# A change to a kernel

A Trainium2 kernel in Tile. Each change is traced through the code before it is run; then its result is given, and at the end why.

## The inputs

From the reference program:

~~~python
D_MODEL = 1024
BATCH = 1
SEQ = 512
DEPTH = 2
GRID_W = 64
CTX_LEN = 256
N_AB_LAYERS = (DEPTH + 1) // 2
N_C_LAYERS = DEPTH // 2
RW_HEADS = 8
RW_HEAD_DIM = 64
RW_DIM = RW_HEADS * RW_HEAD_DIM
DECAY_LORA = 64
ICLR_LORA = 64
GATE_LORA = 128
RW_COLS = 3 * RW_DIM + 2 * DECAY_LORA + 2 * ICLR_LORA + GATE_LORA
RW_SPLITS = (RW_DIM, 2 * RW_DIM, 3 * RW_DIM, 3 * RW_DIM + DECAY_LORA, 3 * RW_DIM + 2 * DECAY_LORA,
             3 * RW_DIM + 2 * DECAY_LORA + ICLR_LORA, 3 * RW_DIM + 2 * DECAY_LORA + 2 * ICLR_LORA)
LN_X_EPS = 64e-5
MLA_HEADS = 8
MLA_NOPE = 64
MLA_ROPE = 32
MLA_V = 64
MLA_QK = MLA_NOPE + MLA_ROPE
MLA_Q_RANK = 384
MLA_KV_RANK = 256
MLA_COLS = MLA_Q_RANK + MLA_KV_RANK + MLA_ROPE
AB_IN = RW_COLS + MLA_COLS
AB_OUT = RW_DIM + MLA_HEADS * MLA_V
GQA_HEADS = 16
GQA_KV_HEADS = 4
GQA_HEAD_DIM = 64
GQA_IN = (GQA_HEADS + 2 * GQA_KV_HEADS) * GQA_HEAD_DIM
N_EXPERTS = 16
N_GROUPS = 4
EXPERTS_PER_GROUP = N_EXPERTS // N_GROUPS
TOP_K = 2
~~~

The reference program's inputs, by name, type and shape:

~~~text
x: float32 [1, 512, 1024]
c: float32 [1, 1024]
ctx: float32 [1, 256, 1024]
c_ctx: float32 [1024]
ada_w: float32 [2, 1024, 6144]
ada_b: float32 [2, 6144]
norm1_g: float32 [2, 1024]
norm2_g: float32 [2, 1024]
ab_w_in: float32 [1, 1024, 2592]
ab_w_out: float32 [1, 1024, 1024]
rw_mu: float32 [1, 1920]
rw_w0: float32 [1, 2, 512]
rw_w2: float32 [1, 2, 64, 512]
rw_a0: float32 [1, 2, 512]
rw_a2: float32 [1, 2, 64, 512]
rw_k_k: float32 [1, 512]
rw_k_a: float32 [1, 512]
rw_r_k: float32 [1, 8, 64]
rw_g2: float32 [1, 128, 512]
rw_ln_w: float32 [1, 512]
rw_ln_b: float32 [1, 512]
mla_g_qa: float32 [1, 384]
mla_w_q_up: float32 [1, 384, 768]
mla_g_kva: float32 [1, 256]
mla_w_kv_up: float32 [1, 256, 1024]
mla_g_q: float32 [1, 96]
mla_g_k: float32 [1, 96]
gqa_w_in: float32 [1, 1024, 1536]
gqa_w_out: float32 [1, 1024, 1024]
gqa_g_q: float32 [1, 64]
gqa_g_k: float32 [1, 64]
router_w: float32 [1024, 16]
router_b: float32 [16]
moe_w_gate: float32 [2, 16, 1024, 256]
moe_w_up: float32 [2, 16, 1024, 256]
moe_w_down: float32 [2, 16, 256, 1024]
shared_w_gate: float32 [2, 1024, 256]
shared_w_up: float32 [2, 1024, 256]
shared_w_down: float32 [2, 256, 1024]
~~~

## The kernel

This version passes the check below. Parts that the changes do not touch are left out, as marked.

~~~python
import numpy as np
from contextlib import ExitStack, nullcontext
import concourse.bass as bass
import concourse.tile as tile
from concourse import mybir
F32=mybir.dt.float32; F32R=mybir.dt.float32r; I32=mybir.dt.int32
AF=mybir.ActivationFunctionType; ALU=mybir.AluOpType
PSUM=bass.MemoryType.PSUM; DRAM=bass.MemoryType.DRAM; SEG=[0]; CAP=1.4; PARTS=('ma', 'ga')
FI={9:(0,1),10:(3,4)}; TL=((2,),(5,))
CDEC=float(np.exp(np.float64(-0.5)))
def vw(ap, dims, off=0):
    return bass.AP(tensor=ap.tensor, offset=ap.offset+off, ap=[list(ap.ap[0])]+[list(d) for d in dims])
class Plan:
# ... lines 14 to 25 left out
        def tile(self,shape,dt,**k):
            t=self.pool.tile(shape,dt,**k)
            key=(id(self),k.get('tag') or k['name']); R=self.plan.slots.setdefault(key,[]); R.append(Plan.tid(t)); n=k.get('bufs',self.bufs)
            if len(R)>n: self.plan.prev[R[-1]]=R[-1-n]
            return t
    def __init__(self,tc,nc):
        self.tc,self.nc,self.on,self.slots,self.prev,self.pools=tc,nc,False,{},{},[]
# ... lines 33 to 36 left out
    def pool(self,p,bufs=1): self.pools.append(Plan.Pool(self,p,bufs)); return self.pools[-1]
# ... lines 38 to 48 left out
        ps,pn=x.ap[0]; ps=max(ps,1); p0=x.offset//ps; f0=x.offset%ps
# ... lines 50 to 53 left out
    def keep(self,eng,m,f,a,k):
# ... lines 55 to 62 left out
        for x,w in [(x,False) for x in ins]+[(x,True) for x in outs]:
# ... lines 64 to 67 left out
            R=self.acc.setdefault(nm,[])
# ... lines 69 to 121 left out
    def stop(self):
        self.on=False; ops=self.ops; N=len(ops)
# ... lines 124 to 138 left out
        while st:
# ... lines 140 to 151 left out
        while done<len(G):
            for e in self.ENG:
                while free[e]<=now and ready[e]:
# ... lines 155 to 163 left out
            nx=[]
            if fut: nx.append(fut[0][0])
            while wake and wake[0]<=now: heapq.heappop(wake)
            if wake: nx.append(wake[0])
            if not nx: break
            now=max(now,min(nx))
            while fut and fut[0][0]<=now:
# ... lines 171 to 182 left out
def rsqrt(nc,sp,x,n,scale,eps,name,bufs=2,e=None):
    e=e or nc.vector
    v=sp.tile([128,n],F32,name=name+"v",bufs=bufs); y=sp.tile([128,n],F32,name=name+"y",bufs=bufs); t=sp.tile([128,n],F32,name=name+"t",bufs=bufs)
    nc.vector.tensor_scalar(v,x,scale,eps,op0=ALU.mult,op1=ALU.add)
    nc.vector.tensor_scalar(y.bitcast(I32),v.bitcast(I32),1,None,op0=ALU.logical_shift_right)
    nc.vector.tensor_scalar(y.bitcast(I32),y.bitcast(I32),-1,MAGIC,op0=ALU.mult,op1=ALU.add)
    for _ in range(3):
        e.tensor_tensor(t,y,y,ALU.mult)
        if e is nc.gpsimd:
            e.tensor_tensor(t,t,v,ALU.mult); e.tensor_scalar(t,t,-0.5,1.5,op0=ALU.mult,op1=ALU.add); e.tensor_tensor(y,t,y,ALU.mult)
        else:
            e.scalar_tensor_tensor(t,t,-0.5,v,op0=ALU.mult,op1=ALU.mult); e.scalar_tensor_tensor(y,t,1.5,y,op0=ALU.add,op1=ALU.mult)
    return y
def rwkv(tc, nc, K, y, bon, sa):
    ident=K['ident']; W=6; NS=4; sp=pp=None; psum=None; last=[None]
# ... lines 198 to 200 left out
    def big(nm): return psum(nm) if pp is None else pp.tile([128,4,128],F32,tag="big",name=nm,bufs=4)
    def both(nm,tag,n): return pp.tile([128,2,4,64],F32,tag=tag,name=nm,bufs=n)
# ... lines 203 to 205 left out
    def ring(nm,sh,n):
        R=RG.setdefault(nm,[[],0]); i=R[1]%n; R[1]+=1
# ... lines 208 to 219 left out
    def prep(w,d):
        sp=sa; pre=U_.setdefault(w,[])
# ... lines 222 to 227 left out
        a=T4("a"); lora=((K['w2'],K['tw1'],K['w0h'],sg,d,big("psw")),(K['a2'],K['a1'],K['a0h'],a,1-d,big("psa")))
        for hp in range(4):
            for wt,x,_,_,g,ps in lora: nc.tensor.matmul(ps[:,hp,:],lhsT=wt[64*g:64*g+64,hp*128:(hp+1)*128],rhs=x[64*g:64*g+64,t0:t0+128],start=True,stop=True)
        for _,_,bias,o,_,ps in lora:
# ... lines 232 to 317 left out
                V.tensor_reduce(vw(Ts,[[16,n],[1,n]],o+16*n),t3,mybir.AxisListType.X,ALU.add)
            yield
        for ci in range(2):
            nc.sync.dma_start(blocks(TR[ci]),Ts[HS[ci]])
            for h,hs in enumerate(HS):
                nc.sync.dma_start(TQ[ci][hs,0:4],half(TR[ci],h,0,4)); nc.sync.dma_start(TP[ci][hs,4:8],half(TR[ci],h,4,4))
        yield
    def tmat(w,ci):
        Ad=U_[w,ci][0]; P,Q=TP[ci],TQ[ci]; f=lambda t: t.rearrange("p a b -> p (a b)")
        Aoff=sp.tile([128,2,4,2,64],F32,name="Aoff",bufs=1); ZZ=Aoff.rearrange("p d a b t -> p (d a b t)").rearrange("p (i d a t) -> p i d a t",i=2,d=2,a=4)
        for d in range(2): nc.vector.tensor_tensor(Aoff[:,d],vw(Ad[:,d],[[64,4],[0,2],[1,64]]),vw(K['moff'][d],[[0,4],[64,2],[1,64]]),ALU.mult)
        nc.vector.transpose(f(P[:,0:4]),f(Q[:,0:4])); nc.vector.transpose(f(Q[:,4:8]),f(P[:,4:8]))
        psG=bigm("psG")
        for d in range(2): mm(psG[:,d],lambda h,hp: Aoff[:,d,hp,h,:],lambda h,hp: Q[:,4*d+hp,:])
        L=Lb[0]
        for h,hs in enumerate(HS): nc.scalar.copy(L[hs,:,:,h],psG[hs])
        z=lambda d,hp: P[:,4*d+hp,:]; T=Tb[ci]; td=P.rearrange("p (d h) t -> p d h t",d=2)
        yield
        for i in range(3):
            psX=bigm("psX")
            for d in range(2): mm(psX[:,d],lambda h,hp: L[:,d,hp,h,:],lambda h,hp: z(d,hp))
            if i<2:
                Z=ZZ[:,i]; nc.vector.tensor_tensor(Z,psX,td,ALU.add); z=lambda d,hp,Z=Z: Z[:,d,hp,:]
                yield
            else:
                for h,hs in enumerate(HS): nc.vector.tensor_tensor(T[hs,:,:,h],psX[hs],td[hs],ALU.add)
        yield
    def chain(w,ci):
        _,rb,bkt=U_.pop((w,ci)); su=U_.pop((w,ci,'S')); T=Tb[ci]; pre=U_[w]
        nxs=U_.get((w+ci,1-ci,'S')); cs=[chunk(w,d,ci) for d in range(2)]
        if w+ci==0:
            for h,hs in enumerate(HS): nc.vector.memset(su[hs,:,h,0],0.0)
        psX=chm("cX")
        for d in range(2): mm(psX[:,d],lambda h,hp: pre[d][1][:,cs[d],h,hp,:],lambda h,hp: su[:,d,h,0,hp,:])
        X=sp.tile([128,2,4,64],F32,name="X",bufs=1); nc.scalar.copy(X,psX)
        yield
        psU=chm("cU")
        for d in range(2): mm(psU[:,d],lambda h,hp: T[:,d,hp,h,:],lambda h,hp: X[:,d,hp,:])
        for h,hs in enumerate(HS): nc.scalar.copy(su[hs,:,h,1],psU[hs])
        yield
        if nxs is not None:
            psS=chm("cS")
            for d in range(2):
                for hp in range(4):
                    for h,hs in enumerate(HS):
                        nc.tensor.matmul(psS[hs,d,hp,:],lhsT=bkt[:,d,hp,64*h:64*h+64],rhs=su[:,d,h,1,hp,:],start=True,stop=False,skip_group_check=True)
                        nc.tensor.matmul(psS[hs,d,hp,:],lhsT=ident[:,hs],rhs=su[:,d,h,0,hp,:],start=False,stop=True,skip_group_check=True)
            for h,hs in enumerate(HS):
                if ci==0: nc.scalar.copy(nxs[hs,:,h,0],psS[hs])
                else:
                    for d in range(2): nc.vector.tensor_tensor(nxs[hs,d,h,0],psS[hs,d],vw(U_[w+1][d][3][hs],[[1,4],[0,64]]),ALU.mult)
        psY=chm("cY")
        for h,hs in enumerate(HS):
            for i in range(8): d,hp=divmod(i,4); nc.tensor.matmul(psY[hs,d,hp,:],lhsT=su[hs,d,h,0,hp,:],rhs=pre[d][1][hs,cs[d],2,hp,:],start=i==0,stop=False,skip_group_check=True)
            for i in range(8): d,hp=divmod(i,4); hy=nc.tensor.matmul(psY[hs,d,hp,:],lhsT=su[:,d,h,1,hp,:],rhs=rb[:,d,h,hp,:],start=False,stop=True,skip_group_check=True)
        for d in range(2): addy(psY[:,d],win(w,d)*2+cs[d])
        if w+1<W: vload(w+1,ci)
        yield
    def steps(j):
        w,ci=divmod(j,2)
        u=units(w,ci)
        if ci==0:
            yield next(u); yield next(u)
            yield from prep(w,1)
            yield from u
        elif w+1<W:
            yield next(u); yield next(u)
            yield from prep(w+1,0)
            yield from u
        else: yield from u
    def rwout(w,room):
        t0=128*w; s=slice(t0,t0+128)
        yv=vw(y,[[768,4],[1,128]],t0); w4=lambda t: vw(t,[[128,4],[1,128]])
        (d,sq,v,bv),ps_,sp=room()
        g2,sel2,lnw,lnb=[K[n] for n in ('g2','sel2','lnw','lnb')]
        nc.sync.dma_start(w4(v),vw(K['vD'],[[768,4],[1,128]],t0))
        sg=sp.tile([128,128],F32,name="sgw",bufs=2); nc.sync.dma_start(sg,K['sgd'][:,s])
        ps=ps_("rm"); nc.tensor.matmul(ps,lhsT=K['bo64'],rhs=yv,start=True,stop=True)
        nc.vector.tensor_tensor(w4(d),yv,w4(ps),ALU.subtract)
        nc.scalar.activation(sq,d,AF.Square)
# ... lines 398 to 404 stand in the diff
        yield
        for q in range(4): nc.scalar.activation(d[:,128*q:128*q+128],d[:,128*q:128*q+128],AF.Identity,scale=lnw[:,q:q+1],bias=lnb[:,q:q+1])
        ps=ps_("rb")
        for q in range(4): nc.tensor.matmul(ps[:,128*q:128*q+128],lhsT=sel2[:,128*q:128*q+128],rhs=bon[:,s],start=True,stop=True)
        nc.vector.tensor_tensor(bv,ps,v,ALU.mult)
        nc.gpsimd.tensor_tensor(d,d,bv,ALU.add)
        yield
        ps=ps_("rg")
        for q in range(4): nc.tensor.matmul(ps[:,128*q:128*q+128],lhsT=g2[:,128*q:128*q+128],rhs=sg,start=True,stop=True)
        nc.vector.tensor_tensor(yv,w4(d),w4(ps),ALU.mult)
        yield
    def spare():
        A,B=[ring("BK",None,2).rearrange("p a b c d -> p (a b c d)") for _ in range(2)]
        return (A[:,0:512],A[:,512:1024],B[:,0:512],B[:,512:1024]),lambda nm: big(nm).rearrange("p a b -> p (a b)"),sp
    def outs(ws,room):
        for w in ws: yield from rwout(w,room)
    def tail(room): return merge(*[outs(ws,room) for ws in TL])
    def then(*gs):
        for g in gs: yield from g
    def thread():
        N=2*W
        vload(0,0); vload(0,1)
        yield from merge(tmat(0,0),then(prep(1,0),steps(2)))
        for j in range(N):
            g=[chain(*divmod(j,2))]
            if j+1<N: g.append(then(*([tinv(j//2+1)] if j%2 else []),tmat(*divmod(j+1,2))))
            if j+3<N: g.append(steps(j+3))
            if j in FI: g.append(outs(FI[j],spare))
            yield from merge(*g[::-1])
    def early(ps):
        nonlocal psum
        psum=ps; lm=sa.tile([128,256],F32,name="lm"); LM.append(lm); l3=lm.rearrange("p (a b) -> p a b",a=16)
        nc.gpsimd.memset(lm,1.0); nc.gpsimd.affine_select(l3,l3,[[1,16],[-1,16]],ALU.is_ge,0.0,base=0,channel_multiplier=0)
        TP.append(sa.tile([128,8,64],F32,name="TP0")); nc.gpsimd.memset(TP[0],0.0)
        for i in range(2):
            TR.append(K['dp'].tile([64,16,129],F32,name=f"tdr{i}"))
            for h,hs in enumerate(HS): nc.sync.dma_start(half(TR[i],h,0,8),TP[0][hs])
        TQ.append(sa.tile([128,8,64],F32,name="TQ0")); TP.append(sa.tile([128,8,64],F32,name="TP1")); TQ.append(sa.tile([128,8,64],F32,name="TQ1"))
        yield from then(prep(0,0),prep(0,1),units(0,0),units(0,1),tinv(0))
    def body(s,p):
        nonlocal sp,pp
        sp,pp=s,p
        for L,nm,n in ((Lb,"L",1),(Tb,"T",2)): L.extend(sp.tile([128,2,4,2,64],F32,name=f"{nm}{len(L)}") for _ in range(n))
        for t in Lb+Tb: nc.gpsimd.memset(t,0.0)
        return thread(),tail
    return early,body
def merge(*gs):
    live=[[g,1.0,0.0] if not isinstance(g,tuple) else [g[0],float(g[1]),0.0] for g in gs]
    while live:
        t=min(live,key=lambda x: x[2])
        SEG[0]+=1
        try: next(t[0]); t[2]+=1.0/t[1]
        except StopIteration: live.remove(t)
        yield
def run_all(g):
    for _ in g: pass
class Lazy(dict):
    def __missing__(self,k):
        self[k]=self.make[k](); return self[k]
def masks():
    out={}
    idx=np.arange(64); s=idx[:,None]; t=idx[None,:]
    for d in range(2):
        st=(s<t) if d==0 else (s>t); inc=(s<=t) if d==0 else (s>=t)
        off=st&((s//16)!=(t//16))
        b=np.zeros((2,64,2,64),np.float32)
        for h in range(2): b[h,:,h,:]=off
        out[f'moff{d}']=b.reshape(128,128)
        for n,m in (('mstr',st),('minc',inc)): out[f'{n}{d}']=np.concatenate([m,m],0).astype(np.float32)
    out['ident']=np.eye(128,dtype=np.float32)
    sm=np.ones((128,260),np.float32); sm[:,::65]=0; out['smask']=sm
    return out
EPS=1e-6
def pack_front(I):
    f=np.float32
    A=lambda x: np.ascontiguousarray(x,dtype=f)
    o={}
    o['xin']=A(np.concatenate([I['ctx'][0],I['x'][0]],0))
    c2=np.stack([I['c_ctx'],I['c'][0]],-1)
    cc=np.zeros((128,8,32),f); cc[:,:,:2]=c2.reshape(8,128,2).transpose(1,0,2)
    o['cT']=cc.reshape(128,256)
    o['ada_w']=A(I['ada_w'].reshape(2,8,128,3,4,2,256).transpose(0,3,2,1,5,4,6).reshape(2,3,128,8,2048))
    b=I['ada_b'].reshape(2,3,4,512); bb=np.zeros((2,3,128,512),f)
    for g in range(4):
        for c in range(2): bb[:,:,32*g+c]=b[:,:,g]
    o['ada_b']=bb
    w=I['ab_w_in'][0]; sw=lambda v,n: np.concatenate([v[...,:n],v[...,n+64:n+128],v[...,n:n+64],v[...,n+128:]],-1); w=sw(w,1664)
    o['w_rw']=A(w[:,:1920].reshape(8,128,15,128).transpose(2,1,0,3))
    o['w_mla']=A(w[:,1920:].reshape(8,128,2,336).transpose(2,1,0,3))
    fm=lambda v: np.asarray(v,f).reshape(-1,128).T
    par=[('n1g',fm(I['norm1_g'])),('n2g',fm(I['norm2_g'])),('mu',fm(sw(np.asarray(I['rw_mu'][0]),1664))),('w0',fm(I['rw_w0'][0])),('a0',fm(I['rw_a0'][0])),
         ('kk',fm(I['rw_k_k'][0])),('ka',fm(I['rw_k_a'][0])),('rk',fm(I['rw_r_k'][0])),('lnw',fm(I['rw_ln_w'][0])),('lnb',fm(I['rw_ln_b'][0])),
         ('gqa',fm(I['mla_g_qa'][0])),('gkva',fm(I['mla_g_kva'][0]))]
    off=0; PO={}
    for n,a in par: PO[n]=(off,a.shape[1]); off+=a.shape[1]
    o['par']=A(np.concatenate([a for _,a in par],1))
    o['w2']=A(I['rw_w2'][0].reshape(128,512)); o['a2']=A(I['rw_a2'][0][::-1].reshape(128,512))
    o['g2']=A(I['rw_g2'][0])
    s2=np.zeros((128,4,128),f)
    for q in range(4):
        for par in range(2): s2[32*q+par,q,par*64:par*64+64]=1
    o['sel2']=s2.reshape(128,512)
    return o
PAR=[('n1g',16),('n2g',16),('mu',15),('w0',8),('a0',8),('kk',4),('ka',4),('rk',4),('lnw',4),('lnb',4),('gqa',3),('gkva',2)]
PO={}; _o=0
for _n,_c in PAR: PO[_n]=(_o,_c); _o+=_c
NPAR=_o
def consts():
    m=masks(); cols=[]
    for n in ('ident','moff0','moff1','mstr0','mstr1','minc0','minc1','smask'): cols.append(m[n])
    bo=np.zeros((128,128),np.float32); bo[:64,:64]=1; bo[64:,64:]=1; cols.append(bo)
    hs=np.zeros((128,32),np.float32)
    for h in range(2): hs[64*h:64*h+64,h]=1
    cols.append(hs)
    return np.concatenate(cols,1)
CO={}; _o=0
for _n,_c in (('ident',128),('moff0',128),('moff1',128),('mstr0',64),('mstr1',64),('minc0',64),('minc1',64),('smask',260),('bones',128),('hsel',32)): CO[_n]=(_o,_c); _o+=_c
NCST=_o
def split(nc, hi, lo, src, e1, e2):
    e1(hi,src)
    return e2(lo,src,hi.bitcast(F32),ALU.subtract)
class Kn: pass
def setup(tc,nc,K,gp,D):
    ct=gp.tile([128,8,32],F32,name="ct"); nc.scalar.dma_start(ct.rearrange("p a b -> p (a b)"),D['cT'])
    K.sc=gp.tile([128,8,32],F32,name="sct")
    nc.scalar.activation(K.sc,ct,AF.Silu)
    cst=gp.tile([128,NCST],F32,name="cst"); nc.gpsimd.dma_start(cst,D['cst'])
    K.c={n:cst[:,o:o+c] for n,(o,c) in CO.items()}
    par=gp.tile([128,NPAR],F32,name="par"); nc.gpsimd.dma_start(par,D['par'])
    K.p={n:par[:,o:o+c] for n,(o,c) in PO.items()}
    K.ident=K.c['ident']
    K.eps=gp.tile([128,4],F32,name="epst")
    for i,v in enumerate((1e-6,1e-12,64e-5,0.0)): nc.vector.memset(K.eps[:,i:i+1],v)
    K.fm=[gp.tile([128,48,2],F32,name=f"fm{l}") for l in range(2)]
    K.ms=gp.tile([128,6,4],F32,name="ms"); K.rq=gp.tile([128,6,2],F32,name="rq")
    K.AB={}
def ada(tc,nc,K,l,groups,D,ring,pp,sp):
    for g in groups:
        ps=pp()
        for k in range(8):
            w=ring([128,2048],"adaw"); ld=nc.sync.dma_start(w,D['ada_w'][l,g,:,k,:])
            for q in range(4):
                    nc.tensor.matmul(ps[32*q:32*q+32,:],lhsT=K.sc[:,k,:],rhs=vw(w,[[1024,2],[1,256]],256*q),start=k==0,stop=k==7,skip_group_check=True,tile_position=(0,32*q))
        b=sp.tile([128,512],F32,name="adab"); nc.scalar.dma_start(b,D['ada_b'][l,g])
        r=sp.tile([128,512],F32,name="adar"); nc.vector.tensor_tensor(r,ps,b,ALU.add)
        pt=pp()
        for j in range(4): nc.tensor.transpose(pt[:,128*j:128*j+128],r[:,128*j:128*j+128],K.ident)
        nc.scalar.copy(K.fm[l][:,16*g:16*g+16,:].rearrange("p (q j) c -> p q j c",q=4),
                       vw(pt,[[32,4],[128,4],[1,2]]))
        nc.scalar.dma_start(K.rows[l,g],r)
    return ld
# ... lines 556 to 573 stand in the diff
            nc.scalar.copy(K.fm[l][:,16*g:16*g+16,:].rearrange("p (q j) c -> p q j c",q=4),
                           vw(pt,[[32,4],[128,4],[1,2]]))
            nc.sync.dma_start(K.rows[l,g],r)
def mkAB(nc,K,gp,l,which,scb,shb):
    A=gp.tile([128,8,2],F32,name=f"A{l}{which}")
    g=K.p['n1g' if which==1 else 'n2g'][:,8*l:8*l+8]
    nc.vector.tensor_scalar(A,K.fm[l][:,scb:scb+8,:],1.0,None,op0=ALU.add)
    nc.vector.tensor_tensor(A,A,vw(g,[[1,8],[0,2]]),ALU.mult)
    K.AB[l,which]=(A,K.fm[l][:,shb:shb+8,:])
def norm_T(tc,nc,K,A,B,tiles,seg,hi,lo,lf,pp):
    def tr():
        for k in range(8):
            for (c,t0,n) in seg:
                ps=pp()
                for j in range(n): nc.tensor.transpose(ps[:,128*j:128*j+128],tiles[t0+j][:,128*k:128*k+128],K.ident)
                (nc.scalar.copy if n>2 else nc.vector.tensor_copy)(lf[:,k,128*t0:128*(t0+n)],ps[:,:128*n])
    def mod():
        for k in range(8):
            for (c,t0,n) in seg:
                s=slice(128*t0,128*(t0+n))
                nc.scalar.activation(lf[:,k,s],lf[:,k,s],AF.Identity,scale=A()[:,k,c:c+1],bias=B()[:,k,c:c+1])
            split(nc,hi[:,k],lo[:,k],lf[:,k],nc.vector.tensor_copy,nc.vector.tensor_tensor)
            yield k
    return tr,mod
FB=3; LF=8; NQ=2
def front(tc,nc,K,D,rkk,vD,pm,Vd,sgd,lora,early):
    tw1,a1,w2,a2=lora
    with tc.tile_pool(reuse_waits="tile",name="fr",bufs=1) as sp, tc.tile_pool(reuse_waits="tile",name="frp",bufs=8-NQ,space=PSUM) as pp_, tc.tile_pool(reuse_waits="tile",name="frq",bufs=NQ,space=PSUM) as pq_:
        pp_,pq_=nc.pool(pp_,8-NQ),nc.pool(pq_,NQ)
        pp=lambda: pp_.tile([128,512],F32,name="ps")
        pq=lambda: pq_.tile([128,512],F32,name="psq")
        hi=sp.tile([128,8,768],F32R,name="hhi"); lo=sp.tile([128,8,768],F32R,name="hlo")
        LT=slice(256,768); CX=slice(0,256); FT=(12,13,14,4,5,6,7,0,1,2,3,8,9,10,11)
        def load3(src,v=lambda t: t):
            w=v(sw.tile([128,8,128],F32,name="w",bufs=FB)); nc.sync.dma_start(w,src)
            W=[v(sw.tile([128,8,128],F32R,name="w"+x,bufs=FB)) for x in "hl"]; split(nc,*W,w,nc.scalar.copy,nc.vector.tensor_tensor)
            return W
        def load(ft): return load3(D['w_rw'][ft])
        def wlat(half):
            return [[x[:,k] for x in W] for k0,n in ((0,3),(3,3),(6,2))
                    for W in (load3(D['w_mla'][half,:,k0:k0+n,:],lambda t: t.rearrange("p a b -> p (a b)")[:,:336*n].rearrange("p (k c) -> p k c",c=336)),) for k in range(n)]
        def inproj(W,p1,p2,ks):
            for ps,sl,n in ((p1,LT,512),(p2,CX,256)):
                for k in ks:
                    for j,(a,b) in enumerate(((W[0],hi),(W[0],lo),(W[1],hi))):
                        nc.tensor.matmul(ps[:,:n],lhsT=a[:,k,:],rhs=b[:,k,sl],start=k+j==0,stop=k==7 and j==2)
        pw=tc.tile_pool(reuse_waits="tile",name="frw",bufs=1); sw=nc.pool(pw.__enter__())
        with tc.tile_pool(reuse_waits="tile",name="frx",bufs=1) as sx:
            ring=lambda sh,nm: sx.tile(sh,F32,tag="adaw",name=nm,bufs=5)
            xT=sx.tile([128,8,768],F32,name="xT")
            xn=[sx.tile([128,1024],F32,name=f"xn{i}") for i in range(6)]
            for i in range(6): nc.sync.dma_start(xn[i],D['xin'][128*i:128*i+128,:])
            xss=sx.tile([128,6],F32,name="xss")
            for i,x in enumerate(xn):
                nc.scalar.activation(xT.rearrange("p a b -> p (a b)")[:,1024*i:1024*i+1024],x,AF.Square,accum_out=xss[:,i:i+1])
            r=rsqrt(nc,sx,xss,6,1.0/1024,EPS,"xr",1)
            for i,x in enumerate(xn):
                if i%2: nc.scalar.activation(x,x,AF.Copy,scale=r[:,i:i+1])
                else: nc.vector.tensor_scalar(x,x,r[:,i:i+1],None,op0=ALU.mult)
            tr,mod=norm_T(tc,nc,K,lambda:A,lambda:B,xn,[(1,2,4),(0,0,2)],hi,lo,xT,pp)
            tr()
            last=ada(tc,nc,K,0,[0],D,ring,pq,sx)
            mkAB(nc,K,K.gp,0,1,8,0)
            A,B=K.AB[0,1]
            with tc.issue_after(last.ins): head=[(ft,load(ft),pp(),pp()) for ft in FT[:3]]
            for k in mod():
                for _,w,p1,p2 in head: inproj(w,p1,p2,(k,))
        with tc.tile_pool(reuse_waits="tile",name="fry",bufs=1) as sy:
            mu1=sy.tile([128,15],F32,name="mu1"); nc.vector.tensor_scalar(mu1,K.p['mu'],-1.0,1.0,op0=ALU.mult,op1=ALU.add)
            kh=sy.tile([128,4],F32,name="kh"); nc.vector.tensor_scalar(kh,K.p['kk'],0.5,None,op0=ALU.mult)
            muh=sy.tile([128,15],F32,name="muh"); nc.vector.tensor_scalar(muh,K.p['mu'],0.5,None,op0=ALU.mult)
            for fi,ft in enumerate(FT):
                if fi<3: _,_,p1,p2=head[fi]
                else:
                    W=load(ft); p1=pp(); p2=pp(); inproj(W,p1,p2,range(8))
                if fi==LF:
                    for t,n in ((w2,'w2'),(a2,'a2')): nc.sync.dma_start(t,D[n])
                pb=sy.tile([128,771],F32,name="pb",bufs=2)
                nc.gpsimd.memset(vw(pb,[[257,2]]),0.0); nc.gpsimd.memset(pb[:,770:771],0.0)
                nc.scalar.copy(pb[:,258:770],p1); nc.scalar.copy(pb[:,1:257],p2[:,:256])
# ... lines 654 to 694 left out
        with tc.tile_pool(reuse_waits="tile",name="frz",bufs=1) as sy:
            sy=nc.pool(sy)
            def latent():
                for half in range(2):
                    W=WL if half==0 else wlat(1)
# ... lines 700 to 709 left out
            nc.start(); run_all(merge(latent(),early(lambda nm: pp().rearrange("p (a b) -> p a b",a=4)))); nc.stop()
            t=sy.tile([128,6,2],F32,name="mst"); nc.vector.tensor_tensor(t[:,:,0],K.ms[:,:,0],K.ms[:,:,1],ALU.add); nc.vector.tensor_scalar(t[:,:,1],K.ms[:,:,2],1.5,None,op0=ALU.mult)
            r=rsqrt(nc,sy,t.rearrange("p i c -> p (i c)"),12,1.0/384,EPS,"rqa",1)
# ... lines 713 to 798 left out
def mla(tc,nc,K,D,pm,oT,tail,mid):
    with tc.tile_pool(reuse_waits="tile",name="ml",bufs=1,side="right") as sp:
        sp=nc.pool(sp)
# ... lines 802 to 806 left out
        with tc.tile_pool(reuse_waits="tile",name="mlu",bufs=1) as su, tc.tile_pool(reuse_waits="tile",name="ro2",bufs=1,side="right") as sr, tc.tile_pool(reuse_waits="tile",name="mlp",bufs=1,space=PSUM) as pp_:
            su,sr,pp_=nc.pool(su),nc.pool(sr),nc.pool(pp_)
            pp=lambda nm,n: pp_.tile([128,512],F32,name=nm,bufs=n)
# ... lines 810 to 812 left out
            W={}
# ... lines 814 to 825 left out
            def room(): return [sr.tile([128,512],F32,name="ro"+x,bufs=2) for x in ("d","s","v","b")],lambda nm: pp("ro",1),sr
            def tiles():
              for i in range(6): yield from tile_(i)
            def tile_(i):
# ... lines 830 to 833 left out
                for j0,jn in ((0,3),(3,2)):
                    pt=pp("pt",2)
# ... lines 836 to 842 left out
                for u in range(2):
                    pq=pp("pq",3); j=0
# ... lines 845 to 850 left out
                for u in range(2):
                    pk=pp("pk",2); j=0
# ... lines 853 to 874 left out
                r8=rsqrt(nc,su,s8,16,1.0/96,EPS,"r8")
# ... lines 876 to 882 left out
        with tc.tile_pool(reuse_waits="tile",name="mla",bufs=1) as sa, tc.tile_pool(reuse_waits="tile",name="msc",bufs=2,space=PSUM) as psc, tc.tile_pool(reuse_waits="tile",name="mpt",bufs=2,space=PSUM) as ppt, tc.tile_pool(reuse_waits="tile",name="mpv",bufs=2,space=PSUM) as ppv:
# ... lines 884 to 905 left out
def outload(nc,D,wname,sw):
    def load(u):
        P=[]
        for k2 in range(4):
            w=sw.tile([128,2,512],F32,name="w",bufs=2); nc.sync.dma_start(w,D[wname][u,:,2*k2:2*k2+2])
            P.append([sw.tile([128,2,512],F32R,name="w"+y,bufs=4) for y in "hl"]); split(nc,*P[-1],w,nc.scalar.copy,nc.vector.tensor_tensor)
        return P
    return load
# ... lines 914 to 918 left out
def outproj(nc,K,load,W,oTs,l,xs,streams,sp,pq,half,after,ga):
    for u in range(2):
        if u: W=load(u)
# ... lines 922 to 962 left out
def moe_rows(nc,K,D,l,make,cs):
    g=make("n"); nc.scalar.dma_start(g,bass.AP(tensor=D['n2row'].tensor,offset=D['n2row'].offset+1024*l,ap=[[0,128],[1,1024]]))
    R={}
# ... lines 966 to 971 left out
def moe_norm(nc,K,D,l,xs,streams,AB,h2d,sc,sp,pq):
# ... lines 973 to 975 left out
        ps=pq("prk",1); id4=K.ident; cs=sorted(AB); n=len(cs)
# ... lines 977 to 988 left out
    def after(i):
# ... lines 990 to 1002 left out
        r=rsqrt(nc,sp,ss,1,1.0/1024,EPS,"rn2")
# ... lines 1004 to 1009 left out
def raw(nc,pool,src,tag="w",n=6):
    R=[]
# ... lines 1012 to 1015 left out
def moe(tc,nc,K,D,l,xs,streams,AB,sc,wr,shared,S,N,h2d,Yd,wtab,side,free,pp,done,ahead):
    T=len(xs); NF=NE+S; NB=NF+MAXO
    with ExitStack() as st:
        pool=lambda nm,**k: st.enter_context(tc.tile_pool(reuse_waits="tile",name=nm+str(l),bufs=1,**k))
        sp,sw,sx=[pool(n,side=side) for n in ("mo","mw","mx")]
# ... lines 1021 to 1029 left out
        def load(R,n=0,first=False):
            P=[]
            for j,w in enumerate(R): P.append([sw.tile([128,1024],F32R,name="w"+y,bufs=8) for y in "hl"]); split(nc,*P[-1],w,nc.scalar.copy,(nc.gpsimd if (j<n if first else j>=6-n) else nc.vector).tensor_tensor)
            return P
# ... lines 1034 to 1039 left out
        def turn(xg,plain):
            xT=[(sl if y=="l" else sx).tile([128,1024],F32 if plain else F32R,tag="xT"+y,name="xT"+y,bufs=2) for y in ("h" if plain else "hl")]
            for u in range(2):
                pt=pp("pt",3)
# ... lines 1044 to 1046 left out
        def ffn(xT,P,emit,mid=lambda: None,hold=()):
# ... lines 1048 to 1051 left out
            ps=pp("ps",2)
            for k in range(8): mul(ps,[t[:,128*k:128*k+128] for t in xT],[t[:,512*(k%2):512*(k%2)+512] for t in P[k//2]],k==0,k==7)
            with ExitStack() as st_:
# ... lines 1055 to 1058 left out
                pt=pp("pt",3)
                for f in range(2): nc.tensor.transpose(pt[:,128*f:128*f+128],g[:,128*f:128*f+128],K.ident)
                gt=[sx.tile([128,256],F32 if plain else F32R,tag="gt"+y,name="gt"+y,bufs=2) for y in ("h" if plain else "hl")]; put(gt,pt[:,:256])
                for u in range(2):
                    py=pp("py",2)
# ... lines 1064 to 1080 left out
        with tc.tile_pool(reuse_waits="tile",name=f"mr{l}",bufs=1) as sr:
            R=lambda nm,*sh: sr.tile([128,*sh],F32,name=nm)
# ... lines 1083 to 1111 left out
            prk=pp("prk",1)
# ... lines 1113 to 1153 left out
            pid=pp("prk",1)
# ... lines 1155 to 1207 left out
        def rest():
            n=nc.values_load(nrem[0:1,0:1],min_val=0,max_val=MAXO)
            with tc.For_i(0,n,1) as it:
# ... lines 1211 to 1214 left out
                for i in range(T):
                    nc.vector.tensor_scalar(id_[:,1:2],id_[:,0:1],-128.0*i,None,op0=ALU.add)
                    oh=sx.tile([128,128],F32,tag="g",name="oh",bufs=2); nc.vector.tensor_scalar(oh,C['io'],id_[:,1:2],None,op0=ALU.is_equal)
                    for u in range(2):
                        s=slice(512*u,512*u+512); po=pp("py",2); nc.tensor.matmul(po,lhsT=oh,rhs=y[:,s],start=True,stop=True)
# ... lines 1220 to 1228 left out
        def put_on(j):
            nonlocal W,P
            with tc.issue_after(seen[HP].ins) if j<2 else nullcontext(),tc.issue_after(K.evac.ins) if j<2 else nullcontext(): P=load(W,PP if j==0 else PL if j==1 else P0 if S else P1,j==0)
            W=fetch(j+1)
# ... lines 1233 to 1241 left out
        W=wr[3] if len(wr)>2 else fetch(0)
# ... lines 1243 to 1267 left out
def gpart(nc,D,wr,u):
    R=[]
    for k2 in range(4):
        R.append(wr.tile([128,2,512],F32,tag="w",name="wg",bufs=6)); nc.sync.dma_start(R[-1],D['w_g'][u,:,2*k2:2*k2+2])
    return R
def gqa(tc,nc,K,D,xs,rn,wr,W2,oT,room,mid):
    X=mybir.AxisListType.X
    with tc.tile_pool(reuse_waits="tile",name="gq",bufs=1) as sp:
        qt=sp.tile([128,4,16,64],F32,name="qt"); kt_=sp.tile([128,6,4,64],F32,name="kt"); vv=sp.tile([128,6,4,64],F32,name="vv")
        with tc.tile_pool(reuse_waits="tile",name="gu",bufs=1) as su, tc.tile_pool(reuse_waits="tile",name="gp",bufs=5,space=PSUM) as pp_:
# ... lines 1278 to 1286 left out
            def load(R,n=4):
                P=[]
                for j,w in enumerate(R):
                    P.append([su.tile([128,2,512],F32R,name="w"+y,bufs=5) for y in "hl"]); split(nc,*P[-1],w,nc.scalar.copy,(nc.vector if j<n else nc.gpsimd).tensor_tensor)
                return P
            def project(u,i,P):
                lat=i>=2; ps=pp_.tile([128,512],F32,name="ps"); j=0
# ... lines 1294 to 1312 left out
                r=rsqrt(nc,su,s8[:,:n],n,1.0/64,EPS,f"r{n}")
# ... lines 1314 to 1316 left out
            for t0 in (0,2,4):
# ... lines 1318 to 1321 left out
                for k in range(8):
# ... lines 1323 to 1327 left out
                    if t0==0 and k%2==W2K:
                        with tc.issue_after(late.ins): P.extend(load(W2[k//2:k//2+1],NV if k<4 else 0))
# ... lines 1330 to 1346 left out
            for u in (0,1):
                P=load(gpart(nc,D,wr,u))
                if u:
                    R=room(); pt=lambda: pp_.tile([128,512],F32,name="pt",bufs=3)
# ... lines 1351 to 1353 left out
        with tc.tile_pool(reuse_waits="tile",name="gat",bufs=1) as sa, tc.tile_pool(reuse_waits="tile",name="gsc",bufs=2,space=PSUM) as psc, tc.tile_pool(reuse_waits="tile",name="gpt",bufs=2,space=PSUM) as ppt, tc.tile_pool(reuse_waits="tile",name="gpv",bufs=2,space=PSUM) as ppv:
# ... lines 1355 to 1365 left out
INS=['cst','sel2','xin','cT','ada_w','ada_b','w_rw','w_mla','par','w2','a2','g2','wq','wkv','mg','w_out','ropem','ropeg','w_ex','w_sh','rw','rb','n2row','cmoe','w_g','g_out','gg']
def pack(I):
    I={k:np.asarray(v) for k,v in I.items()}
# ... lines 1369 to 1371 left out
def program(tc,D,out):
    nc=Plan(tc,tc.nc)
    with tc.tile_pool(reuse_waits="tile",name="g",bufs=1) as gp, tc.tile_pool(reuse_waits="tile",name="dr",bufs=1,space=DRAM) as dp:
# ... lines 1375 to 1385 left out
        py,gy=pool("gy"); y=gy.tile([128,4,768],F32,tag="y",name="y")
# ... lines 1387 to 1404 left out
        with tc.tile_pool(reuse_waits="tile",name="rwp",bufs=1) as sp, tc.tile_pool(reuse_waits="tile",name="rwps",bufs=1,space=PSUM) as pp:
            sp,pp=nc.pool(sp),nc.pool(pp); main,tail=body(sp,pp); nc.start()
            run_all(merge((ada_steps(nc,tc,K,[(0,1),(0,2),(1,0),(1,1),(1,2)],D,sp,pp,lambda: None),1),(main,PM)))
# ... lines 1408 to 1411 left out
        W=[]
# ... lines 1413 to 1416 left out
        mla(tc,nc,K,D,pm,oT,tail,ahead0); pw,load,W=W[0][0],W[1],W[2]
# ... lines 1418 to 1426 left out
        with tc.tile_pool(reuse_waits="tile",name="op",bufs=1) as sp:
# ... lines 1428 to 1435 left out
            outproj(nc,K,load,W,[[t[:,k%4] for t in (oT if k>3 else mixT)] for k in MIXK],0,xs,st,sp,pq,lambda: yr[:,next(it)%4],moe_norm(nc,K,D,0,xs,st,mo,h2d[0],sc,nm,pq),ga)
# ... lines 1437 to 1439 left out
        def done(i,t,p):
            nc.scalar.activation(t,xs[i],AF.Square,accum_out=ssn[:,i:i+1])
            if i%2: nc.gpsimd.tensor_copy(rn[:,i-1:i+1],rsqrt(nc,p,ssn[:,i-1:i+1],2,1.0/1024,EPS,"rnn",e=nc.gpsimd))
# ... lines 1443 to 1445 left out
        def late():
            close(pr); p5,g5=pool("g5","right"); pw,gw=pool("ow1","right"); load=outload(nc,D,'g_out',nc.pool(gw))
            oT=[g5.tile([128,8,512],F32R,name="o1"+x) for x in "hl"]; o1.extend((p5,pw,oT,load)); return oT
        gqa(tc,nc,K,D,xs,rn,gr,WG,late,lambda: [gx.tile([128,1024],F32R,tag=t,name="f"+t) for t in ("x0","x1","mG0")],lambda: o1.append(o1[3](0)))
        p5,pw,oT,load,W=o1
        pr,gr=pool("wr1"); pr2,gr2=pool("mq1"); pt1,tg=pool("gt1"); ga=gates(nc,K,1,[1],tg); mo=moe_rows(nc,K,D,1,lambda n: gx.tile([128,1024],F32,tag={"n":"x0","A1":"mG0","B1":"x1","G1":"mG1"}[n],name="l"+n),(1,)); sc=gr.tile([128,4,4,4],F32,name="sc1")
        pn,nm=pool("nm1"); np1,npp1=pool("nmp1",space=PSUM); pq=lambda n,b: npp1.tile([128,512],F32,name=n,bufs=b)
        with tc.tile_pool(reuse_waits="tile",name="og",bufs=1) as sp:
            SR=shared(1)(gr); W0=first_load(nc,D,1,gr2)
            outproj(nc,K,load,W,[[t[:,k] for t in oT] for k in range(8)],1,xs[2:],[1]*4,sp,pq,lambda: sp.tile([128,512],F32,name="t",bufs=2),moe_norm(nc,K,D,1,xs[2:],[1]*4,mo,h2d[1],sc,nm,pq),ga)
# ... lines 1456 to 1464 left out
    D={k:nc.dram_tensor("in_"+k,v.shape,mybir.dt.from_np(v.dtype),kind="ExternalInput").ap() for k,v in arr.items()}
# ... lines 1466 to 1470 left out
~~~

## The check

Each version is built for the chip and then run in the instruction-level simulator with its race detector on. The run must end, and the outputs must be finite and agree with the reference within bounds. A version can fail by a data race, a semaphore race, a deadlock, NaN or inf, wrong values, a read of memory that it has not written, or a refusal by the build. The simulator fills memory that was never written with NaN and refuses most reads of bytes that still belong to an earlier tile. Tile gives a tile its slot at its first write; tiles of one tag take their slots in the order in which the code first writes them, while other ready work may be reordered; a deadlock over slots is found when the kernel is built. The race detector takes semaphore waits and drains, with what follows from them, as order. Queue order serves between TensorE's matmuls and transposes, except in the row-tile case below; on another engine it does not order a compute instruction's write after an earlier compute instruction's read, whatever the distance. It also counts as data races, when nothing orders them, two engines on one PSUM bank and 32-partition quadrant, reads included; two matmuls from different row tiles of one tiling mode into one bank and quadrant; and two Pool instructions in which different Q7 cores both read or both write the same 16 partitions, the cores being counted from each operand's start partition. A wait on an engine's compute instruction covers its earlier compute instructions. Most reads of SBUF or PSUM bytes last written under another tensor's name are refused, padding included.

## Change 1, to the kernel above

~~~diff
--- before.py
+++ after.py
@@ -398,7 +398,7 @@
         yield
         ps=ps_("rv")
         for q in range(4): nc.tensor.matmul(ps[32*q:32*q+32,0:128],lhsT=K['hs64'],rhs=sq[:,128*q:128*q+128],start=True,stop=True,skip_group_check=True,tile_position=(0,32*q))
-        r=rsqrt(nc,sp,ps[:,0:128],128,1.0,64e-5,"ror",2)
+        r=rsqrt(nc,sp,ps[:,0:128],128,1.0,64e-5,"ror",1)
         ps=ps_("rr")
         for q in range(4): nc.tensor.matmul(ps[:,128*q:128*q+128],lhsT=sel2[:,128*q:128*q+128],rhs=r,start=True,stop=True)
         nc.vector.tensor_tensor(d,d,ps,ALU.mult)
@@ -556,18 +556,19 @@
 def ada_steps(nc,tc,K,lgs,D,sp,pp,last):
     todo=[(l,g,k,h) for l,g in lgs for k in range(8) for h in range(2)]
     def load(l,g,k,h):
-        w=sp.tile([128,1024],F32,name="adaw",bufs=2); nc.gpsimd.dma_start(w,D['ada_w'][l,g,:,k,1024*h:1024*h+1024]); return w
-    q=[load(*x) for x in todo[:2]]
+        w=sp.tile([128,1024],F32,name="adaw",bufs=3); nc.gpsimd.dma_start(w,D['ada_w'][l,g,:,k,1024*h:1024*h+1024]); return w
+    q=[load(*x) for x in todo[:3]]
     for i,(l,g,k,h) in enumerate(todo):
         if k+h==0:
-            ps=pp.tile([128,512],F32,name="psa",bufs=1); r=sp.tile([128,512],F32,name="adar"); nc.sync.dma_start(r,D['ada_b'][l,g])
+            ps=pp.tile([128,512],F32,name="psa",bufs=1)
         w=q.pop(0)
         with tc.issue_after(last()) if last() is not None else nullcontext():
             for c in range(4):
                 nc.tensor.matmul(ps[32*c:32*c+32,256*h:256*h+256],lhsT=K.sc[:,k,:],rhs=w[:,256*c:256*c+256],start=k+h==0,stop=k==7,skip_group_check=True,tile_position=(0,32*c))
-        if i+2<len(todo): q.append(load(*todo[i+2]))
+        if i+3<len(todo): q.append(load(*todo[i+3]))
         yield
         if k+h==8:
+            r=sp.tile([128,1024],F32,tag="adaw",name="adar",bufs=3)[:,0:512]; nc.sync.dma_start(r,D['ada_b'][l,g])
             nc.vector.tensor_tensor(r,ps,r,ALU.add)
             pt=pp.tile([128,512],F32,tag="psa",name="pta",bufs=1)
             for j in range(4): nc.tensor.transpose(pt[:,128*j:128*j+128],r[:,128*j:128*j+128],K.ident)
~~~

### Trace

1. The diff, in order.
   - `rwout`: the `rsqrt` tags `rorv`, `rory`, `rort` go from 2 buffers to 1, each [128,128] F32.
   - `ada_steps.load`: tag `adaw` ([128,1024] F32, 4096 bytes per partition) goes from 2 to 3 slots.
   - The initial queue goes from 2 loads to 3, and the refill index from `i+2` to `i+3`.
   - At `k+h==0`, the `adar` tile and its bias DMA are removed.
   - At `k+h==8`, `r` becomes the first 512 columns of a [128,1024] tile with `tag="adaw"`, `bufs=3`, loaded from `D['ada_b'][l,g]`.
   - PSUM tag `psa` keeps its single slot.

2. The `ror` tags. Can one buffer make a cycle? `v` is filled from `ps`, `y` is refined, and `r` is read by the four `rr` matmuls; all of this stands between two yields of `rwout`. A second `rwout`, merged from `TL`, therefore writes its `rorv` after the first has issued all its uses of `y`. Those uses need only `ps_("rr")`, which follows `rv` in the same step. Nothing that those uses need waits for the second call's `ror` tiles. The suspicion closes; this is a loss of overlap only.

3. Space in the `rwp` pool: `adaw` adds 4096 bytes, `adar` gives back 2048, and three `ror` tiles give back 3×512 = 1536. The growth is 512 bytes per partition. The total cannot be formed from the printed lines.

4. Operands. `r` is [128,512] F32 in SBUF, written by `nc.sync.dma_start` before `tensor_tensor(r,ps,r,ALU.add)`; the add has one PSUM input and one SBUF input, which the Trainium skill's PSUM page allows for VectorE. Columns 512 to 1023 are not read through the printed view. The transposes read `r` in 128-column slices up to 512. Nothing is wrong here.

5. Load indices. `todo` lists 16 entries for each of five groups, 80 in all. The initial loads are w0, w1, w2. Trip i=0 uses w0, then loads w3; trip i=1 uses w1, then loads w4. In a middle trip, i=8, w8 is used and w11 is loaded. The last load is at i=76, of w79. Each new load takes the slot of the weight consumed in the same trip, so the plain part of the ring turns over correctly.

6. Is `adar` really in that ring? `load` gives only `name="adaw"`. `Plan.tile` forms its key from `k.get('tag') or k['name']`, so name `adaw` and tag `adaw` are one key, with n=3. `psa` and `pta` share a tag by the same convention.

7. The first group end. `k+h==8` holds only for k=7, h=1, hence i=15. In that trip w15 is popped and multiplied, then `load(*todo[18])` makes w18, which can take w15's slot. After the yield, `r` is created. The ring's tiles so far are w0 to w18, nineteen of them, so `r` has index 19, and `prev[R[-1]]=R[-1-n]` names index 16: w16. At that point the three slots hold w16, w17 and w18.

8. Can any of the three be released before `r` is written? Each one's only reader is its own trip's matmuls, at i=16, 17 and 18. All three trips write the second group's `ps`, created at i=16 with `name="psa",bufs=1`. The tag order of `psa` is first `ps`, then `pta`, then second `ps`. So the second `ps` needs the single slot after `pta` is released.

9. What does `pta` need? Its transposes read `r` after the add, and the add needs the bias DMA into `r`. The cycle is: DMA into `r` → free `adaw` slot → matmuls of w16 (or w17, w18) → `psa` slot → release of `pta` → transposes of `r` → DMA into `r`. Does reordering of ready work break it? No: none of these is ready, and first writes within each tag keep code order. The old `adar` had its own tag, which kept this edge out.

10. Does the last group escape? At i=79 no loads remain and w77, w78 and w79 are consumed, so `r` finds a slot. The first four ends (i=15, 31, 47, 63) each have three weights of the following group loaded. The first is met whenever w18 is first written before `r`.

11. In `Plan.stop`, the loop has `if not nx: break` when nothing can become ready; what follows is left out. Tile is bound by the slot edges of steps 7 to 9.

12. Weighing: the `ror` change, indices and operands close; the ring cycle at i=15 follows from the code's order and needs no race. The forecast is a slot deadlock, expected while the kernel is built.

Verdict before the run: it deadlocks (chance of passing: 3 in 100).

### Result

The version deadlocked.

~~~text
DeadlockException: Deadlock detected!
Tile yr_8962 (needed by I-8963, InstDMACopy from kernel.py::21) is waiting for a slot of tag 'y' of pool 'gy' (bufs=1); all of that tag's slots are held by y_92.
Tile adar_2376 (needed by I-3396, InstDMACopy from kernel.py::180) is waiting for a slot of tag 'adaw' of pool 'rwp' (bufs=3); all of that tag's slots are held by adaw_2368, adaw_2369, adaw_2373.
If the tiles on a line above must be live at the same time, raise bufs= for their tag or give some of them another tag.
  line 1468, in kernel: with tile.TileContext(nc,schedule_with_timeline_sim=True) as tc:
~~~

## Trying a fix

Steps 7 to 9 found this: adar_2376 is the first group's r, and adaw_2368, adaw_2369 and adaw_2373 are w16, w17 and w18. A repair can put r before w18 in the ring. The yr_8962 line reports a later tile of tag y.

~~~diff
--- before.py
+++ after.py
@@ -566,8 +566,9 @@
             for c in range(4):
                 nc.tensor.matmul(ps[32*c:32*c+32,256*h:256*h+256],lhsT=K.sc[:,k,:],rhs=w[:,256*c:256*c+256],start=k+h==0,stop=k==7,skip_group_check=True,tile_position=(0,32*c))
+        if k+h==8:
+            r=sp.tile([128,1024],F32,tag="adaw",name="adar",bufs=3)[:,0:512]; nc.sync.dma_start(r,D['ada_b'][l,g])
         if i+3<len(todo): q.append(load(*todo[i+3]))
         yield
         if k+h==8:
-            r=sp.tile([128,1024],F32,tag="adaw",name="adar",bufs=3)[:,0:512]; nc.sync.dma_start(r,D['ada_b'][l,g])
             nc.vector.tensor_tensor(r,ps,r,ALU.add)
             pt=pp.tile([128,512],F32,tag="psa",name="pta",bufs=1)
~~~

At i=15 r follows w15, w16 and w17 and needs only w15's slot, whose matmuls use the first ps. w18 then waits for w16 or r, and neither needs w18. The same holds at i=31, 47 and 63; i=79 has no load. No bytes are added to the failing version. The remaining risk is the left-out ordering in Plan.stop. Chance of passing: 85 in 100.

The patched version deadlocked.

~~~text
DeadlockException: Deadlock detected!
Tile yr_8962 (needed by I-8963, InstDMACopy from kernel.py::21) is waiting for a slot of tag 'y' of pool 'gy' (bufs=1); all of that tag's slots are held by y_92.
Tile adar_2456 (needed by I-4030, InstDMACopy from kernel.py::180) is waiting for a slot of tag 'adaw' of pool 'rwp' (bufs=3); all of that tag's slots are held by adaw_2448, adaw_2454, adaw_2457.
If the tiles on a line above must be live at the same time, raise bufs= for their tag or give some of them another tag.
  line 1469, in kernel: with tile.TileContext(nc,schedule_with_timeline_sim=True) as tc:
~~~

### A second try, on top of the first

The ring cycle was rightly named, but the first patch fell short. The slots are held by adaw_2448, adaw_2454 and adaw_2457; 2457 exceeds 2456, so the load created after r was written first. The numbers lie 80 above the first message's, so this is likely i=31, with w32, w33 and w34. `Plan.tile` sets `prev[R[-1]]=R[-1-n]`. In w32, w33, r, w34, n=3 pairs w34 with w32, whose matmuls are recorded only at i=32; w35 is likewise paired with w33. Plan likely derives its edges from accesses already recorded, so w34's DMA could pass r's. The setting line is the `i+3` refill beside r in the ring. A repair can record w34 after w32's matmuls and w35 after w33's: leave two weights queued at `k+h==8` and `k+h==0`, then three. The yr_8962 line again concerns a later tile.

~~~diff
--- before.py
+++ after.py
@@ -568,5 +568,5 @@
         if k+h==8:
             r=sp.tile([128,1024],F32,tag="adaw",name="adar",bufs=3)[:,0:512]; nc.sync.dma_start(r,D['ada_b'][l,g])
-        if i+3<len(todo): q.append(load(*todo[i+3]))
+        while len(q)<(2 if k+h in (0,8) else 3) and i+1+len(q)<len(todo): q.append(load(*todo[i+1+len(q)]))
         yield
         if k+h==8:
~~~

No load follows r at i=31. Trip 32 loads w34, trip 33 loads w35 and w36, and trip 34 loads w37. Their ring predecessors w32, w33, r and w34 have then all been used in recorded code. w34 thus stands behind w32, the third ps, pta and r. All 80 loads still occur once, in order. The remaining risk is the left-out rules of Plan, since no run has passed the scheduler yet. Chance of passing: 83 in 100.

The patched version passed the check.

The pass bears out the refill counts; the patched version was not run on a chip. The patch cures the fault, giving up the third queued weight at each `k+h==8` and `k+h==0`, needlessly at i=0, where no `r` precedes. How Plan records edges remains a guess at left-out lines. "The numbers lie 80 above" holds for 2448 and 2456 only: 2454 and 2457 lie 85 and 84 above 2369 and 2373.

## Why change 1 failed

The rule that decides the first deadlock comes from the check's text: tiles of one tag are first written in the order in which the code writes them, and a tile takes its slot at its first write. Before the change the bias had its own tag, so no prefetched weight could hold the slot it needed.

The first try points to a second rule, inferred from the message and from left-out lines of `Plan`. The order of the code here is only what the program hands to `Plan`, which orders the instructions before Tile sees them, likely by edges taken from accesses already recorded. `prev` pairs a tile with the one n places back in its ring. On that reading, the pairing protects a slot only when the earlier tile's last use is recorded before the later tile's first write.

In the unchanged ring of two, the load made in trip i follows the matmuls of w[i], its predecessor. Putting `r` among the weights shifts the pairing by one place, so the refill has to lag by one for two trips.

On a chip. The build stops while the instructions are being ordered, so no program exists and nothing reaches a chip.

On a chip. The build stops while the instructions are being ordered, so no program exists and nothing reaches a chip.

The trace in hindsight. The forecast was right, and by the real cause. Steps 7 to 9 decided it and hold. Recounted: 80 entries, last load at i=76, 512 bytes of growth, group ends 15, 31, 47 and 63. Step 11 rests on left-out lines of `stop`, as it says, and step 3 leaves the space total open. What the trace did not reach is that a different code order alone need not be kept, as the first try showed. The patched version keeps the single-buffer `ror` tags and the same ring, and passes, which settles the doubts about these.

To carry over. When a tile joins the ring of a prefetched tag, count which tiles hold the slots at its first write, then check whether their readers wait, by any chain of slots or data (here a single-slot PSUM tag), on something made from the new tile. Where a planner pairs ring tiles by index and takes its edges from accesses already recorded, check also that each predecessor's last use is recorded before its successor's first write.
